# Prologue warm-up length and value-page prefetch point in the sample attention path

A Trainium2 kernel in Tile, reviewed for correctness before it was run.

## The reference

~~~python
import math
import jax, jax.numpy as jnp
from jax import lax
import numpy as np
D_MODEL = 1024
BATCH = 1
SEQ = 512
DEPTH = 1
DEC_BATCH = 8
DEC_SEQ = 4
PAST_LEN = 512
PAGE_SIZE = 128
D_MIX = D_MODEL
H_ATT = 4
ATT_DQ = 64
ATT_KDIM = 2 * ATT_DQ
ATT_DV = D_MIX // 2 // H_ATT
H_ML = 4
ML_DH = D_MIX // 2 // H_ML
FFN_DIM = 2816
NUM_BUCKETS = 32
MAX_DISTANCE = 128
Q_BLOCK = 128
MLSTM_CHUNK = 64
EPS = 1e-6
D_IN = H_ATT * (2 * ATT_KDIM + ATT_DV) + 4 * H_ML * ML_DH + 2 * H_ML
kernel_name = 'hymba_diffattn_mlstm_macaron_step'
def rmsnorm(x, g):
    xf = x.astype(jnp.float32)
    y = xf * lax.rsqrt(jnp.mean(xf * xf, axis=-1, keepdims=True) + EPS)
    return (y * g.astype(jnp.float32)).astype(x.dtype)
def half_ffn(x, g_pre, g_post, w_gate, w_up, w_down):
    h = rmsnorm(x, g_pre)
    u = jax.nn.silu(h @ w_gate) * (h @ w_up)
    return x + 0.5 * rmsnorm(u @ w_down, g_post)
def t5_bucket(rel):
    n = jnp.maximum(rel, 0)
    max_exact = NUM_BUCKETS // 2
    large = max_exact + (jnp.log(jnp.maximum(n, max_exact).astype(jnp.float32) / max_exact)
                         / math.log(MAX_DISTANCE / max_exact) * (NUM_BUCKETS - max_exact)).astype(jnp.int32)
    large = jnp.minimum(large, NUM_BUCKETS - 1)
    return jnp.where(n < max_exact, n, large)
def diff_attention(q, k, v, q_pos, k_pos, rel_bias, lam):
    logits = jnp.einsum('bqhcd,bkhcd->bchqk', q, k, preferred_element_type=jnp.float32) * (ATT_DQ ** -0.5)
    bias = rel_bias[t5_bucket(q_pos[:, None] - k_pos[None, :])].astype(jnp.float32)
    bias = jnp.transpose(bias, (2, 0, 1))
    mask = k_pos[None, :] <= q_pos[:, None]
    logits = jnp.where(mask, logits + bias, -jnp.inf)
    p = jax.nn.softmax(logits, axis=-1)
    a = p[:, 0] - lam * p[:, 1]
    return jnp.einsum('bhqk,bkhd->bqhd', a.astype(v.dtype), v)
def mlstm_chunkwise(q, k, v, ig, fg, C0, n0, m0):
    B, S, H, DK = q.shape
    DV = v.shape[-1]
    L = math.gcd(S, MLSTM_CHUNK)
    nc = S // L
    f32 = jnp.float32
    def chunks(t):
        return t.astype(f32).reshape(B, nc, L, H, -1).transpose(1, 0, 3, 2, 4)
    qc = chunks(q)
    kc = chunks(k) * (DK ** -0.5)
    vc = chunks(v)
    ic = chunks(ig[..., None])[..., 0]
    lfc = jax.nn.log_sigmoid(chunks(fg[..., None])[..., 0])
    causal = jnp.tril(jnp.ones((L, L), dtype=bool))
    def step(carry, xs):
        C, n, m = carry
        qt, kt, vt, it, lf = xs
        b = jnp.cumsum(lf, axis=-1)
        log_d = jnp.where(causal, b[..., :, None] - b[..., None, :] + it[..., None, :], -jnp.inf)
        inter = b + m[..., None]
        m_t = jnp.maximum(inter, jnp.max(log_d, axis=-1))
        d = jnp.exp(log_d - m_t[..., None])
        w_inter = jnp.exp(inter - m_t)
        s = jnp.einsum('bhtd,bhsd->bhts', qt, kt) * d
        num = jnp.einsum('bhts,bhsd->bhtd', s, vt) + w_inter[..., None] * jnp.einsum('bhtd,bhde->bhte', qt, C)
        den = jnp.sum(s, axis=-1) + w_inter * jnp.einsum('bhtd,bhd->bht', qt, n)
        h = num / jnp.maximum(jnp.abs(den), jnp.exp(-m_t))[..., None]
        b_last = b[..., -1]
        log_w = b_last[..., None] - b + it
        m_new = jnp.maximum(b_last + m, jnp.max(log_w, axis=-1))
        ws = jnp.exp(log_w - m_new[..., None])
        fw = jnp.exp(b_last + m - m_new)
        C_new = fw[..., None, None] * C + jnp.einsum('bhs,bhsd,bhse->bhde', ws, kt, vt)
        n_new = fw[..., None] * n + jnp.einsum('bhs,bhsd->bhd', ws, kt)
        return (C_new, n_new, m_new), h
    (C, n, m), h = lax.scan(step, (C0.astype(f32), n0.astype(f32), m0.astype(f32)), (qc, kc, vc, ic, lfc))
    h = h.transpose(1, 0, 3, 2, 4).reshape(B, S, H, DV)
    return h, C, n, m
def token_mix(h, past_k, past_v, C0, n0, m0, rel_bias, lam_init,
              w_in, b_gates, lam_q, lam_k, attn_norm, mlstm_norm, w_out):
    B, S, _ = h.shape
    proj = h @ w_in
    sizes = [H_ATT * ATT_KDIM, H_ATT * ATT_KDIM, H_ATT * ATT_DV,
             H_ML * ML_DH, H_ML * ML_DH, H_ML * ML_DH, H_ML * ML_DH]
    idx = np.cumsum(sizes).tolist()
    q_a, k_a, v_a, q_m, k_m, v_m, o_m, gates = jnp.split(proj, idx, axis=-1)
    q_a = q_a.reshape(B, S, H_ATT, 2, ATT_DQ)
    k_a = k_a.reshape(B, S, H_ATT, 2, ATT_DQ)
    v_a = v_a.reshape(B, S, H_ATT, ATT_DV)
    k_rows = k_a.reshape(B, S, H_ATT, ATT_KDIM)
    if past_k is None:
        P = 0
        k_all, v_all = k_a, v_a
    else:
        P = past_k.shape[1]
        k_all = jnp.concatenate([past_k.reshape(B, P, H_ATT, 2, ATT_DQ).astype(k_a.dtype), k_a], axis=1)
        v_all = jnp.concatenate([past_v.astype(v_a.dtype), v_a], axis=1)
    k_pos = jnp.arange(P + S)
    q_pos = P + jnp.arange(S)
    lam = jnp.exp(jnp.sum(lam_q[0] * lam_k[0])) - jnp.exp(jnp.sum(lam_q[1] * lam_k[1])) + lam_init
    if S > Q_BLOCK and S % Q_BLOCK == 0:
        nb = S // Q_BLOCK
        qb = jnp.swapaxes(q_a.reshape(B, nb, Q_BLOCK, H_ATT, 2, ATT_DQ), 0, 1)
        pb = q_pos.reshape(nb, Q_BLOCK)
        ob = lax.map(lambda a: diff_attention(a[0], k_all, v_all, a[1], k_pos, rel_bias, lam), (qb, pb))
        attn = jnp.swapaxes(ob, 0, 1).reshape(B, S, H_ATT, ATT_DV)
    else:
        attn = diff_attention(q_a, k_all, v_all, q_pos, k_pos, rel_bias, lam)
    attn = (rmsnorm(attn, attn_norm) * (1.0 - lam_init)).reshape(B, S, H_ATT * ATT_DV)
    gates = gates.reshape(B, S, 2, H_ML) + b_gates
    h_m, C, n, m = mlstm_chunkwise(q_m.reshape(B, S, H_ML, ML_DH), k_m.reshape(B, S, H_ML, ML_DH),
                                   v_m.reshape(B, S, H_ML, ML_DH), gates[:, :, 0], gates[:, :, 1], C0, n0, m0)
    h_m = rmsnorm(h_m, mlstm_norm).astype(h.dtype).reshape(B, S, H_ML * ML_DH) * jax.nn.sigmoid(o_m)
    mixed = jnp.concatenate([attn.astype(h.dtype), h_m], axis=-1)
    return mixed @ w_out, k_rows, v_a, C, n, m
def setup_inputs(seed: int = 0) -> dict:
    key = jax.random.key(seed)
    ks = jax.random.split(key, 24)
    n_pages = PAST_LEN // PAGE_SIZE
    n_used = DEC_BATCH * n_pages
    n_phys = n_used + n_used // 4
    def nrm(k, shape, s):
        return jax.random.normal(k, shape, jnp.float32) * s
    x_prompt = nrm(ks[0], (BATCH, SEQ, D_MODEL), 1.0)
    x_sample = nrm(ks[1], (DEC_BATCH, DEC_SEQ, D_MODEL), 1.0)
    cache_k = nrm(ks[2], (DEPTH, n_phys, PAGE_SIZE, H_ATT, ATT_KDIM), 1.0)
    cache_v = nrm(ks[3], (DEPTH, n_phys, PAGE_SIZE, H_ATT, ATT_DV), 1.0)
    state_C = nrm(ks[4], (DEPTH, DEC_BATCH, H_ML, ML_DH, ML_DH), 0.1)
    state_n = nrm(ks[5], (DEPTH, DEC_BATCH, H_ML, ML_DH), 0.1)
    state_m = nrm(ks[6], (DEPTH, DEC_BATCH, H_ML), 1.0)
    page_table = jax.random.permutation(ks[7], n_phys)[:n_used].reshape(DEC_BATCH, n_pages).astype(jnp.int32)
    rel_bias = nrm(ks[8], (NUM_BUCKETS, H_ATT), 0.5)
    norm_gains = 1.0 + nrm(ks[9], (DEPTH, 6, D_MODEL), 0.05)
    ffn_w_gate = nrm(ks[10], (DEPTH, 2, D_MODEL, FFN_DIM), D_MODEL ** -0.5)
    ffn_w_up = nrm(ks[11], (DEPTH, 2, D_MODEL, FFN_DIM), D_MODEL ** -0.5)
    ffn_w_down = nrm(ks[12], (DEPTH, 2, FFN_DIM, D_MODEL), FFN_DIM ** -0.5)
    w_in = nrm(ks[13], (DEPTH, D_MODEL, D_IN), D_MODEL ** -0.5)
    b_i = nrm(ks[14], (DEPTH, 1, H_ML), 0.1)
    b_f = jnp.linspace(3.0, 6.0, H_ML, dtype=jnp.float32)[None, None, :] + nrm(ks[15], (DEPTH, 1, H_ML), 0.1)
    b_gates = jnp.concatenate([b_i, b_f], axis=1)
    lam_q = nrm(ks[16], (DEPTH, 2, ATT_DQ), 0.1)
    lam_k = nrm(ks[17], (DEPTH, 2, ATT_DQ), 0.1)
    attn_norm = 1.0 + nrm(ks[18], (DEPTH, ATT_DV), 0.05)
    mlstm_norm = 1.0 + nrm(ks[19], (DEPTH, ML_DH), 0.05)
    w_out = nrm(ks[20], (DEPTH, D_MIX, D_MODEL), D_MIX ** -0.5)
    return {'x_prompt': x_prompt, 'x_sample': x_sample, 'cache_k': cache_k, 'cache_v': cache_v,
            'state_C': state_C, 'state_n': state_n, 'state_m': state_m, 'page_table': page_table,
            'rel_bias': rel_bias, 'norm_gains': norm_gains, 'ffn_w_gate': ffn_w_gate, 'ffn_w_up': ffn_w_up,
            'ffn_w_down': ffn_w_down, 'w_in': w_in, 'b_gates': b_gates, 'lam_q': lam_q, 'lam_k': lam_k,
            'attn_norm': attn_norm, 'mlstm_norm': mlstm_norm, 'w_out': w_out}
def reference(x_prompt, x_sample, cache_k, cache_v, state_C, state_n, state_m, page_table,
              rel_bias, norm_gains, ffn_w_gate, ffn_w_up, ffn_w_down, w_in, b_gates, lam_q, lam_k,
              attn_norm, mlstm_norm, w_out):
    xp, xs = x_prompt, x_sample
    B, DB = xp.shape[0], xs.shape[0]
    kp_l, vp_l, Cp_l, np_l, mp_l = [], [], [], [], []
    ks_l, vs_l, Cs_l, ns_l, ms_l = [], [], [], [], []
    for l in range(DEPTH):
        g = norm_gains[l]
        lam_init = 0.8 - 0.6 * math.exp(-0.3 * l)
        mix_w = (w_in[l], b_gates[l], lam_q[l], lam_k[l], attn_norm[l], mlstm_norm[l], w_out[l])
        xp = half_ffn(xp, g[0], g[1], ffn_w_gate[l, 0], ffn_w_up[l, 0], ffn_w_down[l, 0])
        xs = half_ffn(xs, g[0], g[1], ffn_w_gate[l, 0], ffn_w_up[l, 0], ffn_w_down[l, 0])
        zC = jnp.zeros((B, H_ML, ML_DH, ML_DH), jnp.float32)
        zn = jnp.zeros((B, H_ML, ML_DH), jnp.float32)
        zm = jnp.zeros((B, H_ML), jnp.float32)
        yp, kp, vp, Cp, npr, mp = token_mix(rmsnorm(xp, g[2]), None, None, zC, zn, zm, rel_bias, lam_init, *mix_w)
        past_k = cache_k[l][page_table].reshape(DB, -1, H_ATT, ATT_KDIM)
        past_v = cache_v[l][page_table].reshape(DB, -1, H_ATT, ATT_DV)
        ys, ksn, vsn, Cs, nsn, msn = token_mix(rmsnorm(xs, g[2]), past_k, past_v, state_C[l], state_n[l], state_m[l],
                                               rel_bias, lam_init, *mix_w)
        xp = xp + rmsnorm(yp, g[3])
        xs = xs + rmsnorm(ys, g[3])
        xp = half_ffn(xp, g[4], g[5], ffn_w_gate[l, 1], ffn_w_up[l, 1], ffn_w_down[l, 1])
        xs = half_ffn(xs, g[4], g[5], ffn_w_gate[l, 1], ffn_w_up[l, 1], ffn_w_down[l, 1])
        kp_l.append(kp); vp_l.append(vp); Cp_l.append(Cp); np_l.append(npr); mp_l.append(mp)
        ks_l.append(ksn); vs_l.append(vsn); Cs_l.append(Cs); ns_l.append(nsn); ms_l.append(msn)
    return (xp, xs,
            jnp.stack(kp_l), jnp.stack(vp_l), jnp.stack(Cp_l), jnp.stack(np_l), jnp.stack(mp_l),
            jnp.stack(ks_l), jnp.stack(vs_l), jnp.stack(Cs_l), jnp.stack(ns_l), jnp.stack(ms_l))
_drawn_inputs = setup_inputs
def setup_inputs(seed=0):
    import zlib
    import numpy as np
    out = dict(_drawn_inputs(seed))
    spreads = {}
    factors = {'lam_q': 8.0, 'lam_k': 15.978, 'mlstm_norm': 2.971, 'attn_norm': 3.76}
    for name, (base, spread) in spreads.items():
        noise = np.random.default_rng([zlib.crc32(name.encode()), seed]).standard_normal(out[name].shape)
        drawn = base * np.exp(spread * noise) if base else spread * noise
        out[name] = __import__('jax').numpy.asarray(drawn.astype(out[name].dtype))
    for name, factor in factors.items():
        out[name] = (out[name] * factor).astype(out[name].dtype)
    return out
~~~

## The kernel before

This version passed the check below.

Parts that the change does not touch are left out, as marked.

~~~python
import math
from contextlib import ExitStack
import numpy as np
import concourse.bass as bass
import concourse.tile as tile
from concourse import mybir
from concourse.bass import IndirectOffsetOnAxis
F32 = mybir.dt.float32
F32R = mybir.dt.float32r
I32 = mybir.dt.int32
AF = mybir.ActivationFunctionType
ALU = mybir.AluOpType
AX = mybir.AxisListType
PSUM = bass.MemoryType.PSUM
D = 1024
SEQ = 512
NB = 8
NT = 4
NS = NB * NT
T = SEQ + NS
HA = 288
HB = T - HA
BLOCKS = (((0, 128), (128, 128), (256, 32)), ((288, 128), (416, 128)))
PAST = 512
PAGE = 128
NPG = PAST // PAGE
H = 4
DH = 128
DQ = 64
FFN = 2816
KT = D // 128
KF = FFN // 128
BAND = slice(128 - NS, 128)
WK = 4
PLAIN = 6
KEEP = 8
LEAD = 3
HALF = T // 2
PRODUCTS = (1, 5, 6, 2, 7, 3, 4)
A_STEPS = 5
KEPT = 3
TAIL = 3
WARM = 10
SETUP = ("t00 t01 t02 t03 t04 h00 h01 a00 h02 w00 a01 t05 h03 a02 t06 t07 m04 h04 w04 w10 d03 h05 a05 m14 "
         "h06 w14 d04 a06 h07 a07 t10 t11 m04 t12 m14 w20 w24 h10 d10 m21 t13 h11 d11 m21 t14 h12 d12 m21 "
         "t15 h13 d13 m21 t16 h14 d14 m21 t17 h15 d15 m21 h16 d16 m21 h17 d17 m21 s01")
NQ = 2
AHEAD = 3
NBK = 32
MAXD = 128
EPS = 1e-6
NEG = -1.0e30
LAM0 = 0.8 - 0.6 * math.exp(-0.3 * 0)
def _bucket(n):
    n = np.maximum(n, 0)
    me = NBK // 2
    ratio = np.maximum(n, me).astype(np.float32) / np.float32(me)
    large = me + (np.log(ratio).astype(np.float32) / np.float32(math.log(MAXD / me))
                  * np.float32(NBK - me)).astype(np.int32)
    return np.where(n < me, n, np.minimum(large, NBK - 1))
class _Pack:
    def __init__(self):
        self.cols = {}
        self.parts = []
        self.w = 0
    def add(self, name, a):
        a = np.asarray(a, np.float32)
        self.cols[name] = (self.w, a.shape[0], a.shape[1])
        self.parts.append((self.w, a))
        self.w += a.shape[1]
    def array(self):
        out = np.zeros((128, self.w), np.float32)
        for o, a in self.parts:
            out[:a.shape[0], o:o + a.shape[1]] = a
        return out
def _constants():
    P = np.arange(128)
    base = _Pack()
    base.add("ident", np.eye(128))
    mix = _Pack()
    mix.add("tri", np.where(P[:, None] <= P[None, :], 0.0, NEG))
    mix.add("pcol", P[:, None])
    h, j, c, t = P // 32, (P % 32) // 8, (P % 8) // 4, P % 4
    cj, ch, ct, cv = P // 32, (P % 16) // 4, P % 4, (P % 32) < 16
    mix.add("sel2", (j[:, None] == cj) & (h[:, None] == ch) & (t[:, None] == ct) & cv)
    mix.add("c0", (c == 0)[:, None])
    mix.add("c1", (c == 1)[:, None])
    hh = np.arange(H)
    mix.add("dmask", (ch[:, None] == hh[None, :]) & cv[:, None])
    s = np.arange(NS)
    mix.add("maskb", P[:, None] % NS // NT == np.arange(NB)[None, :])
    mix.add("maskk", (P[:, None] % NS // NT == np.arange(NB)[None, :]) & (P[:, None] // NS == 1))
    su = _Pack()
    nm = np.zeros((128, 2, NS))
    for g in range(2):
        nm[:, g, :] = np.where((s[None, :] // NT) == (4 * g + j)[:, None], 0.0, NEG)
    su.add("newmask", nm.reshape(128, -1))
    su.add("rows", np.stack([127 - P, (127 - t) * H + h], axis=1))
    sel = np.zeros((36, H, 128))
    for q in range(H):
        sel[q, q] = 1.0
        sel[32 + q, q] = 1.0
    su.add("sel36", sel.reshape(36, -1))
    su.add("mask32", np.where((s[:, None] // NT == s[None, :] // NT) & (s[:, None] <= s[None, :]), 0.0, NEG))
    su.add("lastm", (s[:, None] // NT == s[None, :] // NT) & (s[None, :] % NT == NT - 1))
    su.add("delta", np.repeat(hh[:, None] == hh[None, :], NS, axis=1))
    su.add("rstm", np.tile(s[None, :] % NT != 0, (H, 1)))
    su.add("rsta", np.tile(np.where(s[None, :] % NT == 0, NEG, 0.0), (H, 1)))
    su.add("lampm", np.stack([np.ones(128), -np.ones(128)]))
    i = np.arange(384)
    n = 255 - i
    oh = np.zeros((NBK + 1, 384))
    oh[:NBK] = (_bucket(n)[None, :] == np.arange(NBK)[:, None]) & (n >= 0)[None, :]
    oh[NBK] = np.where(n >= 0, 0.0, NEG)
    su.add("oh", oh)
    return base, mix, su
class _Side:
    def __init__(self):
        self.queues = {}
        self.active = {}
        self.width = {}
    def queue(self, name, width):
        self.queues[name] = []
        self.active[name] = []
        self.width[name] = width
    def add(self, name, gen):
        self.queues[name].append(gen)
    def step(self, *names):
        for name in names or self.queues:
            q, act = self.queues[name], self.active[name]
            while q and len(act) < self.width[name]:
                act.append(q.pop(0))
            for g in list(act):
# ... lines 134 to 159 left out
class _Builder:
# ... lines 161 to 171 left out
    def load_raw(self, src, cols):
        nk = src.shape[1]
        t = self.raw.tile([128, 8, 256], F32, name="raw")
# ... lines 175 to 188 left out
    def w_tiles(self, pool=None):
        return [(pool or self.wt).tile([128, KT, 128], F32R, name=name) for name in ("wh", "wl")]
    def mm3(self, ps, w, xh, xl, k0, first, last):
        nc = self.nc
        for k, (wh, wl) in enumerate(w):
            st = first and k == 0
            sp = k0 + k == last - 1
            nc.tensor.matmul(ps, lhsT=wh, rhs=xh(k0 + k), start=st, stop=False)
# ... lines 197 to 202 left out
    def acc_tile(self, half):
        return self.acc.tile([128, 512], F32, name="acc")[:, 0:self.hw(half)]
    def smp_tile(self, half):
        return self.smp.tile([128, 512], F32, name="smp")[:, 0:self.hw(half)]
    def ps_tile(self):
        return self.aux.tile([128, 512], F32, name="aux")
# ... lines 209 to 219 left out
    def h_tiles(self, half, ffn=False):
        n = self.hw(half)
        pool, name = (self.ha, "ha") if ffn else (self.h8, "h8")
        return [pool.tile([128, KT, HA], F32R, name=name)[:, :, 0:n] for _ in range(2)]
# ... lines 224 to 230 left out
    def h_sums(self, hs, half):
        nc = self.nc
        n = self.hw(half)
        ss = self.tmp.tile([128, HA], F32, name="ssp%d" % half, bufs=1)[:, 0:n]
        for k in range(KT):
            sq = ss if k == 0 else self.tmp.tile([128, HA], F32, name="sq", bufs=3)[:, 0:n]
# ... lines 237 to 241 left out
    def rs(self, hs, half):
        hh, hl, ss, r = hs[half]
        if r is None:
            r = self.rp.tile([128, HA], F32, name="r%d" % half)[:, 0:self.hw(half)]
# ... lines 246 to 248 left out
    def post_tiles(self, pool, name):
        self.yt = [pool.tile([128, KT, HA], F32, name=name)[:, :, 0:self.hw(half)] for half in range(2)]
        self.ssp = [self.tmp.tile([128, HA], F32, name="ssp%d" % half, bufs=1)[:, 0:self.hw(half)] for half in range(2)]
    def post_evac(self, ps, m, half, gi, first, hold=False, x=None, minus=False):
# ... lines 253 to 259 left out
        sq = ss if first else self.tmp.tile([128, HA], F32, name="sqe")[:, 0:self.hw(half)]
# ... lines 261 to 265 left out
    def bridge_rstd(self, half):
        r = self.tmp.tile([128, HA], F32, name="rpost", bufs=1)[:, 0:self.hw(half)]
# ... lines 268 to 293 left out
    def ffn_first(self, li, between=None, lead=None):
        raws = lead or [self.raw.tile([128, 8, 256], F32, name="raw") for _ in range(2)]
        for sub in range(2):
            cs = slice(sub * 128, sub * 128 + 128)
            n = WK if sub == 0 and between else KT
            for k0 in range(0, KT, n):
                for t, w in zip(raws, self.ffn_views(li)):
                    if lead is not None and sub == k0 == 0 and t is raws[0]:
                        continue
                    self.nc.sync.dma_start(out=t[:, k0:k0 + n, cs], in_=w[:, k0:k0 + n, cs])
            if sub == 0 and between:
                between()
        return raws
# ... lines 307 to 320 left out
    def u_tiles(self, li, ctx):
        t = ctx.enter_context(self.tc.tile_pool(name="u%d" % li, bufs=1)).tile([128, 2 * PLAIN, T], F32R, name="u%d" % li)
        return {m: (t[:, 2 * m, :], t[:, 2 * m + 1, :]) for m in range(PLAIN)}
    def right_parts(self, hs, gi, pool, behind):
        nc = self.nc
        X = self.X
# ... lines 327 to 340 left out
    def factors(self, places):
# ... lines 342 to 344 left out
        def parts(p, src):
            place = places[p]
            t[p] = x = place() if callable(place) else place[0].tile([128, 2, WK, HALF], F32R, name=place[1])
# ... lines 348 to 370 left out
    def seven(self, ps, p, w, k0=0, cs=slice(0, 128)):
# ... lines 372 to 374 left out
        for k in range(WK):
            st = k == 0 and p in (1, 5, 2)
            sp = k == WK - 1 and p in (2, 3, 4)
            nc.tensor.matmul(ps, lhsT=wh[:, k0 + k, cs], rhs=high[:, k, :], start=st, stop=False, skip_group_check=True)
            nc.tensor.matmul(ps, lhsT=wh[:, k0 + k, cs], rhs=low[:, k, :], start=False, stop=False, skip_group_check=True)
            self.last_mm = nc.tensor.matmul(ps, lhsT=wl[:, k0 + k, cs], rhs=high[:, k, :], start=False, stop=sp,
                                            skip_group_check=True).ins
    def seven_down(self, w, x0, x1):
        nc = self.nc
        a, b = (self.ps_tile()[:, 0:HALF] for _ in range(2))
        c = self.smp.tile([128, 512], F32, name="smp")[:, 0:HALF]
        p1, p5, u2 = (self.tmp.tile([128, HA], F32, name="sq", bufs=3)[:, 0:HALF] for _ in range(3))
# ... lines 387 to 415 left out
    def quadrants(self, raws, small, put, beside, making):
# ... lines 417 to 424 left out
        for u in range(PLAIN, KF, 2):
# ... lines 426 to 428 left out
            p1, p5, u2 = (small.tile([128, 2, HALF], F32, name=name) for name in ("p1", "p5", "u2"))
            a, b = [], []
            for p in PRODUCTS:
                if u == PLAIN and p == 2:
                    _run(making)
                    loaded = raws(u + 2)
# ... lines 435 to 444 left out
                for r in range(2):
                    if p == 1:
                        a.append(self.acc.tile([128, 512], F32, name="acc")[:, 0:HALF])
                    elif p == 5:
                        b.append(self.ps_tile()[:, 0:HALF])
                    ps = b[r] if p in (5, 3) else self.smp.tile([128, 512], F32, name="smp")[:, 0:HALF] if p == 2 else a[r]
# ... lines 451 to 472 left out
    def ffn(self, li, hs, ws, gpre, gpost, finish, before=None, u=None, lead=None, done=None):
# ... lines 474 to 479 left out
        with ExitStack() as ctx:
            rows = u or self.u_tiles(li, ctx)
            sgs = {}
            def gate_out(pg, m, half, early=False):
                n = self.hw(half)
                sg = self.tmp.tile([128, HA], F32, name="sq", bufs=3)[:, 0:n]
                nc.vector.tensor_tensor(out=sg, in0=pg, in1=self.rs(hs, half), op=ALU.mult)
                if early:
                    t = self.tmp.tile([128, HA], F32, name="sqe")[:, 0:n]
# ... lines 489 to 495 left out
            def upper_out(pu, m, half):
# ... lines 497 to 499 left out
                uu = self.tmp.tile([128, HA], F32, name="rpost", bufs=1)[:, 0:self.hw(half)]
# ... lines 501 to 528 left out
            for k in range(WK):
                if k == 1 and not lead:
                    lead_out()
                for g in second:
# ... lines 533 to 553 left out
            factors = tc.tile_pool(name="t%d" % li, bufs=3)
            making = self.right_parts(hs, gpre, factors.__enter__(), behind)
            more = tc.tile_pool(name="more%d" % li, bufs=1)
# ... lines 557 to 574 left out
            def raws(m):
                g = self.raw.tile([128, 8, 256], F32, name="raw")
                u = self.X.tiles[1].rearrange("p k t -> p (k t)")[:, 0:2048].rearrange("p (k m) -> p k m", k=KT)
                if (m - PLAIN) % 4 == 0:
                    u = small.tile([128, 8, 256], F32, name="rawx")
# ... lines 580 to 583 left out
            def pair(pool, name):
                return pool.tile([128, 2, 2, T], F32R, name=name)
# ... lines 586 to 596 left out
            late = ctx.enter_context(tc.tile_pool(name="late%d" % li, bufs=1))
# ... lines 598 to 601 left out
            own = [self.h8.tile([128, 2, WK, HALF], F32R, name="h8") for _ in range(2)]
# ... lines 603 to 605 left out
            last_x = late.tile([128, tail - 2, T], F32, name="x%d" % li)
            if li == 1:
                self.short = late.tile([NS, D], F32, name="short")
# ... lines 609 to 612 left out
            def tiles(m):
                cs = slice(m * 128, m * 128 + 128)
                r = self.raw.tile([128, 16, 128], F32, name="raw")
# ... lines 616 to 657 left out
            x = late.tile([128, 2, T], F32, name="late%d_1" % li)
# ... lines 659 to 670 left out
            for i in range(1, tail):
                w = list(tiles(KT - 1 - i))
                _take(finish, A_STEPS * i // (tail - 1) - A_STEPS * (i - 1) // (tail - 1))
                product(KT - 1 - i, (1,), w, li == 1 and i == tail - 1)
            next(finish)
    def next_h(self, gi, weights, take):
# ... lines 677 to 691 left out
    def memory(self):
        nc, tc, ec = self.nc, self.tc, self.ctx.enter_context
        self.per = ec(tc.tile_pool(name="per", bufs=1))
        self.h8 = ec(tc.tile_pool(name="h8", bufs=4))
        self.raw = ec(tc.tile_pool(name="raw", bufs=2))
        self.wt = ec(tc.tile_pool(name="wt", bufs=3))
        self.tmp = ec(tc.tile_pool(name="tmp", bufs=2))
        self.rp = ec(tc.tile_pool(name="rp", bufs=1))
        self.acc = ec(tc.tile_pool(name="accp", bufs=3, space=PSUM))
        self.aux = ec(tc.tile_pool(name="auxp", bufs=3, space=PSUM))
        self.smp = ec(tc.tile_pool(name="smpp", bufs=2, space=PSUM))
        per = self.per
        self.xp = ec(tc.tile_pool(name="xp", bufs=1))
        self.X = _Halves(self.x_tile(0), self.x_tile(1))
        self.base = per.tile([128, self.cb.w], F32, name="base")
        self.ident = self.base[:, 0:128]
        self.gain = per.tile([128, 48], F32, name="gain")
        self.ones = per.tile([128, 128], F32, name="ones")
        nc.vector.memset(self.ones, 1.0)
        self.eps = per.tile([128, 1], F32, name="eps")
        nc.vector.memset(self.eps, EPS)
    def x_tile(self, i, shape=(128, WK, T), dtype=F32):
        return self.xp.tile(list(shape), dtype, name="X%d" % i)
    def setup(self):
# ... lines 716 to 721 left out
        early = self.tc.tile_pool(name="early", bufs=1)
        pool = early.__enter__()
        xt = pool.tile([128, 5, D], F32, name="xt")
        gt = pool.tile([48, 128], F32, name="gt")
        nc.scalar.dma_start(out=self.base, in_=self.i["c_base"])
        nc.scalar.dma_start(out=gt, in_=self.i["norm_gains"][0].rearrange("g (k p) -> (g k) p", p=128))
        raws = [self.raw.tile([128, 8, 256], F32, name="raw") for _ in range(2)]
# ... lines 729 to 739 left out
        gp = self.smp.tile([128, 512], F32, name="smp")
        for _ in range(WARM):
            nc.tensor.matmul(gp[:, 0:128], lhsT=self.ones, rhs=self.ones, start=True, stop=True)
        gp = self.ps_tile()
# ... lines 744 to 750 left out
        def turn(half, k):
            c0 = half * HA
            ps = self.acc_tile(0) if half == 0 and k in (3, 4) else self.ps_tile()
            for b, (t0, n) in enumerate(BLOCKS[half]):
                nc.tensor.transpose(ps[:, t0 - c0:t0 - c0 + n], xt[0:n, 3 * half + b, k * 128:k * 128 + 128],
# ... lines 756 to 801 left out
    def mix_consts(self, mp, gk):
        nc = self.nc
        i = self.i
        self.mc = mp.tile([128, self.cm.w], F32, name="mixc")
        nc.sync.dma_start(out=self.mc, in_=i["c_mix"])
        w = self.cs.cols["oh"][0]
        sc = gk.tile([128, w], F32, name="setupc")
        nc.sync.dma_start(out=sc, in_=i["c_setup"][:, 0:w])
        lq = gk.tile([2, 2, DQ], F32, name="lq")
        nc.gpsimd.dma_start(out=lq[:, 0, :], in_=i["lam_q"][0])
        nc.gpsimd.dma_start(out=lq[:, 1, :], in_=i["lam_k"][0])
        self.hg = mp.tile([128, 2], F32, name="hg")
        nc.gpsimd.dma_start(out=self.hg[:, 0:1], in_=i["attn_norm"].rearrange("o d -> d o"))
        nc.gpsimd.dma_start(out=self.hg[:, 1:2], in_=i["mlstm_norm"].rearrange("o d -> d o"))
        pt = gk.tile([128, NB * NPG], I32, name="pt")
# ... lines 817 to 826 left out
        rows = gk.tile([128, 2], I32, name="rows")
        nc.vector.tensor_copy(out=rows, in_=scv("rows"))
        self.strip = mp.tile([128, H, 256], F32, name="strip")
# ... lines 830 to 832 left out
        self.shift = gk.tile([128, 256], F32, name="shift")
# ... lines 834 to 836 left out
        lp = gk.tile([2, DQ], F32, name="lp")
        le = gk.tile([2, 1], F32, name="le")
# ... lines 839 to 844 left out
        self.nlam = mp.tile([128, 1], F32, name="nlam")
        nc.vector.tensor_scalar(out=self.nlam, in0=ps[:, 0:1], scalar1=-1.0, scalar2=-LAM0, op0=ALU.mult, op1=ALU.add)
        self.lamsel = mp.tile([128, 1], F32, name="lamsel")
# ... lines 848 to 850 left out
        ptf = gk.tile([128, NB * NPG], F32, name="ptf")
        nc.vector.tensor_copy(out=ptf, in_=pt)
        nc.vector.tensor_scalar(out=ptf, in0=ptf, scalar1=float(PAGE), scalar2=mcv("pcol"), op0=ALU.mult, op1=ALU.add)
        self.idx = mp.tile([128, NB * NPG], I32, name="idx")
        nc.vector.tensor_copy(out=self.idx, in_=ptf)
    def bias_new(self, mp):
        self.sbias = mp.tile([128, 128], F32, name="sbias")
        self.nc.vector.tensor_copy(out=self.sbias, in_=self.shift[:, 0:128])
        self.sbnew = mp.tile([128, 2, NS], F32, name="sbnew")
# ... lines 860 to 864 left out
    def gate_weights(self):
        nc = self.nc
        win = self.i["w_in"][0].rearrange("(k p) m -> p k m", p=128)
        raw = self.rp.tile([128, 8, 8], F32, name="raw_gates")
        nc.sync.dma_start(out=raw, in_=win[:, :, 28 * 128:28 * 128 + 8])
        w = []
        wh = self.wt.tile([128, KT, 128], F32R, name="wh")
# ... lines 872 to 892 left out
    def gates(self, mp, gk, ig, lf):
# ... lines 894 to 896 left out
        bg = gk.tile([H, 2], F32, name="bg")
        nc.gpsimd.dma_start(out=bg, in_=i["b_gates"][0].rearrange("a h -> h a"))
        m0 = gk.tile([H, NB], F32, name="m0")
# ... lines 900 to 902 left out
        e = gk.tile([H, T], F32, name="e")
# ... lines 904 to 908 left out
        m = gk.tile([H, T], F32, name="m")
# ... lines 910 to 912 left out
        S = slice(SEQ, T)
# ... lines 914 to 916 left out
        d0 = gk.tile([H, NS], F32, name="d0")
        d1 = gk.tile([H, NS], F32, name="d1")
# ... lines 919 to 921 left out
        t8 = gk.tile([H, NB], F32, name="t8")
# ... lines 923 to 926 left out
        ml = gk.tile([H, NB], F32, name="ml")
        nc.vector.tensor_copy(out=ml, in_=m[:, S].rearrange("h (b t) -> h b t", b=NB)[:, :, NT - 1])
        nc.gpsimd.dma_start(out=self.o["m_sample"][0].rearrange("b h -> h b"), in_=ml)
        row_r = gk.tile([H, T], F32, name="row_r")
        w = gk.tile([H, T], F32, name="row_w")
# ... lines 932 to 941 left out
        ce = gk.tile([36, T], F32, name="ce")
# ... lines 943 to 945 left out
        self.rw = mp.tile([128, 2, SEQ], F32R, name="rw")
# ... lines 947 to 951 left out
        self.sel36 = mp.tile([128, H, 128], F32R, name="sel36")
# ... lines 953 to 961 left out
        self.ccol = mp.tile([128, 4, H], F32, name="ccol")
        nc.vector.tensor_copy(out=self.ccol, in_=pv[:, :, 0:H])
        self.ecol = mp.tile([128, 4, H], F32, name="ecol")
        nc.vector.tensor_copy(out=self.ecol, in_=pv[:, :, 32:32 + H])
        cs = gk.tile([NS, H], F32, name="ccols")
        nc.vector.tensor_copy(out=cs, in_=ps[0:NS, 144:144 + H])
        ex = gk.tile([H, 3, H, NS], F32, name="ex")
        dl = self.scv("delta").rearrange("a (h t) -> a h t", h=H)
        es = gk.tile([H, NS], F32, name="es")
# ... lines 971 to 983 left out
        self.sw = mp.tile([128, H, NS], F32, name="sw")
        nc.vector.tensor_copy(out=self.sw, in_=ps[:, 128:256].rearrange("p (h t) -> p h t", h=H))
        self.ecs = mp.tile([128, 1], F32, name="ecs")
        nc.vector.tensor_copy(out=self.ecs, in_=ps[:, 256:257])
        ds = gk.tile([NS, H, NS], F32, name="ds0")
# ... lines 989 to 992 left out
        self.ds = mp.tile([128, H, NS], F32, name="ds")[BAND]
        nc.scalar.copy(out=self.ds, in_=ds)
        wl_ = gk.tile([NS, H, NS], F32, name="wlast")
        nc.vector.tensor_tensor(out=wl_, in0=ds, in1=self.scv("lastm").unsqueeze(1).to_broadcast([NS, H, NS]), op=ALU.mult)
        self.wss = mp.tile([128, H], F32, name="wss")[BAND]
        nc.vector.tensor_reduce(out=self.wss, in_=wl_, axis=AX.X, op=ALU.add)
        nst = gk.tile([NS, 128], F32, name="nst")
# ... lines 1000 to 1002 left out
        self.ncol = mp.tile([128, NS], F32, name="ncol")
# ... lines 1004 to 1033 left out
    def attn_head(self, h, k, v, side):
        nc = self.nc
        hd = self.hd
        kt = hd.tile([128, 4, 128], F32, name="kt")
        vt = hd.tile([128, 4, 132], F32, name="vt")
# ... lines 1039 to 1056 left out
    def key_parts(self, k):
        nc = self.nc
        self.ks = [self.pg.tile([128, 528], F32R, name="cs", bufs=2)[:, 0:SEQ] for _ in range(2)]
# ... lines 1060 to 1063 left out
    def query_parts(self, q):
        nc = self.nc
        self.qt = qt = self.pg.tile([128, 4, 128], F32R, name="vb", bufs=1)
# ... lines 1067 to 1073 left out
    def attn_block(self, h, qb, q, k, vt):
# ... lines 1075 to 1077 left out
        if qb == 0:
            self.key_parts(k)
            self.query_parts(q[:, 0:n])
            yield
        P = []
        z = wk.tile([128, 6], F32, name="z", bufs=6)
        for c in range(2):
            ps = self.ps_tile()
            for a in range(2):
                nc.tensor.matmul(ps[:, 0:n], lhsT=self.qt[:, 2 * a + c, :], rhs=self.ks[c][:, 0:n],
                                 start=a == 0, stop=a == 1)
            L = wk.tile([128, 512], F32, name="L", bufs=5)
            f = max(n - 256, 0)
            strip = self.strip[:, h, :]
            if f:
                nc.vector.tensor_tensor_reduce(L[:, 0:f], ps[:, 0:f], strip[:, 0:1].to_broadcast([128, f]), 1.0, -3.0e38,
                                               ALU.add, ALU.max, z[:, 4 + c:5 + c])
            nc.vector.tensor_tensor_reduce(L[:, f:n], ps[:, f:n], strip[:, 256 - n + f:256], 1.0,
                                           z[:, 4 + c:5 + c] if f else -3.0e38, ALU.add, ALU.max, z[:, c:c + 1])
            nc.vector.tensor_scalar_mul(z[:, c:c + 1], z[:, c:c + 1], -1.0)
            nc.scalar.activation(out=L[:, 0:n], in_=L[:, 0:n], func=AF.Exp, bias=z[:, c:c + 1],
                                 accum_out=z[:, 2 + c:3 + c])
            P.append(L)
        self.blocks_left -= 1
        if qb < 3:
            self.query_parts(q[:, n:n + 128])
        nc.vector.reciprocal(out=z[:, 2:4], in_=z[:, 2:4])
        nc.vector.tensor_tensor(out=z[:, 3:4], in0=z[:, 3:4], in1=self.nlam, op=ALU.mult)
        nc.vector.tensor_scalar(out=P[1][:, 0:n], in0=P[1][:, 0:n], scalar1=z[:, 3:4], scalar2=None, op0=ALU.mult)
        nc.vector.scalar_tensor_tensor(out=P[0][:, 0:n], in0=P[0][:, 0:n], scalar=z[:, 2:3], in1=P[1][:, 0:n],
                                       op0=ALU.mult, op1=ALU.add)
        yield
        yield
        ps = self.ps_tile()
        for kb in range(qb + 1):
            nc.tensor.transpose(ps[:, kb * 128:kb * 128 + 128], P[0][:, kb * 128:kb * 128 + 128], self.ident)
        aT = wk.tile([128, 512], F32, name="aT", bufs=2)
        nc.scalar.copy(out=aT[:, 0:n], in_=ps[:, 0:n])
        yield
        po = self.ps_tile()
        for kb in range(qb + 1):
            nc.tensor.matmul(po[:, 0:128], lhsT=aT[:, kb * 128:kb * 128 + 128], rhs=vt[:, kb, 0:128],
                             start=kb == 0, stop=kb == qb)
        y = wk.tile([128, 128], F32, name="y", bufs=3)
        nc.scalar.activation(out=y, in_=po[:, 0:128], func=AF.Square, accum_out=z[:, 4:5])
        self.rstd_act(z[:, 4:5], DH, z[:, 4:5])
        nc.vector.tensor_scalar(out=y, in0=po[:, 0:128], scalar1=z[:, 4:5], scalar2=None, op0=ALU.mult)
        yield
        self.head_out(y, self.X[:, h, qb * 128:qb * 128 + 128], 0)
    def attn_samples(self):
        nc = self.nc
        wk = self.wk
        caches = [self.i[n][0].rearrange("n p h d -> (n p) (h d)") for n in ("cache_k", "cache_v")]
        def page(which, b, pg):
            t = self.pg.tile([128, 512], F32, name="pgin", bufs=7)
            nc.gpsimd.indirect_dma_start(out=t[:, 0:512], out_offset=None, in_=caches[which],
                                         in_offset=IndirectOffsetOnAxis(ap=self.idx[:, b * NPG + pg:b * NPG + pg + 1], axis=0))
            return t[:, 0:512]
        vtok = self.mp.tile([128, H, 128], F32, name="vas_tok")
        nc.gpsimd.memset(vtok, 0.0)
        todo = [(g, 2 * p + e, j) for g in range(2) for p in range(NPG // 2) for j in range(4) for e in range(2)]
        ahead = [page(0, 4 * g + j, pg) for g, pg, j in todo[:AHEAD]]
        dm = self.mcv("dmask")
        for g in range(2):
            lg = self.smp.tile([128, 512], F32, name="smp")
            todo_scores = []
            def scores(p, j, kT):
                for h in range(H):
                    nc.tensor.matmul(lg[32 * h:32 * h + 32, p * 256:p * 256 + 256], lhsT=self.qz[:, 4 * g + j, h, :],
                                     rhs=kT[:, h, :], start=j == 0, stop=j == 3, tile_position=(0, 32 * h))
            for p in range(NPG // 2):
                for j in range(4):
                    kT = self.pg.tile([128, H, 256], F32, name="pgT", bufs=3)
                    for e in range(2):
                        kp = ahead.pop(0)
                        i = todo.index((g, 2 * p + e, j)) + AHEAD
                        if i < len(todo):
                            ahead.append(page(0, 4 * todo[i][0] + todo[i][2], todo[i][1]))
                        ps = self.smp.tile([128, 512], F32, name="smp")
                        for h in range(H):
                            nc.tensor.transpose(ps[:, h * 128:h * 128 + 128], kp[:, h * 128:h * 128 + 128], self.ident)
                        nc.scalar.copy(out=kT[:, :, e * 128:e * 128 + 128], in_=ps.rearrange("p (h k) -> p h k", h=H))
                    if len(todo_scores) == 2:
                        while todo_scores:
                            scores(*todo_scores.pop(0))
                    todo_scores.append((p, j, kT))
                    if p == 1 and j == 1:
                        vps = [page(1, 4 * g + jj, 0) for jj in range(4)]
                    yield
            if g == 0:
                while self.new_keys < H:
                    yield
                for src, dst, name in ((self.vas, vtok, "v_sample"), (self.kas, None, "k_sample")):
                    ps = self.smp.tile([128, 512], F32, name="smp")
                    for h in range(H):
                        nc.tensor.transpose(ps[0:NS, h * 128:h * 128 + 128], src[:, h, :], self.ident)
                    if dst is None:
                        dst = self.pg.tile([128, H, 256], F32, name="pgT", bufs=3)[:, :, 0:128]
                    dst = dst[BAND]
                    nc.scalar.copy(out=dst, in_=ps[0:NS, :].rearrange("p (h d) -> p h d", h=H))
                    nc.gpsimd.dma_start(out=self.o[name][0].rearrange("b t h d -> (b t) h d"), in_=dst)
                    yield
            ln = self.smp.tile([128, 512], F32, name="smp")
            while todo_scores:
                scores(*todo_scores.pop(0))
            for j in range(4):
                for h in range(H):
                    nc.tensor.matmul(ln[32 * h:32 * h + 32, 0:NS], lhsT=self.qz[:, 4 * g + j, h, :], rhs=self.kas[:, h, :],
                                     start=j == 0, stop=j == 3, tile_position=(0, 32 * h))
            Ls = self.pg.tile([128, PAST + NS], F32, name="Ls", bufs=1)
            z = wk.tile([128, 6], F32, name="z", bufs=6)
            f = PAST - 128
            nc.vector.tensor_tensor_reduce(Ls[:, 0:f], lg[:, 0:f], self.sbias[:, 0:1].to_broadcast([128, f]), 1.0, -3.0e38,
                                           ALU.add, ALU.max, z[:, 3:4])
            nc.vector.tensor_tensor_reduce(Ls[:, f:PAST], lg[:, f:PAST], self.sbias, 1.0, z[:, 3:4], ALU.add, ALU.max, z[:, 0:1])
            nc.vector.tensor_tensor_reduce(Ls[:, PAST:PAST + NS], ln[:, 0:NS], self.sbnew[:, g, :], 1.0, z[:, 0:1],
                                           ALU.add, ALU.max, z[:, 1:2])
            nc.vector.tensor_scalar_mul(z[:, 1:2], z[:, 1:2], -1.0)
            nc.scalar.activation(out=Ls, in_=Ls, func=AF.Exp, bias=z[:, 1:2], accum_out=z[:, 2:3])
            nc.vector.reciprocal(out=z[:, 2:3], in_=z[:, 2:3])
            nc.vector.tensor_tensor(out=z[:, 2:3], in0=z[:, 2:3], in1=self.lamsel, op=ALU.mult)
            s2 = self.pg.tile([128, 128], F32, name="s2", bufs=1)
            nc.vector.tensor_scalar(out=s2, in0=self.mcv("sel2"), scalar1=z[:, 2:3], scalar2=None, op0=ALU.mult)
            yield
            ps = self.smp.tile([128, 512], F32, name="smp")
            for pg in range(NPG):
                nc.tensor.matmul(ps[:, pg * 128:pg * 128 + 128], lhsT=Ls[:, pg * 128:pg * 128 + 128], rhs=s2,
                                 start=True, stop=True)
            aT = self.pg.tile([128, 512], F32, name="saT", bufs=1)
            nc.scalar.copy(out=aT, in_=ps)
            ps2 = self.smp.tile([128, 512], F32, name="smp")
            nc.tensor.matmul(ps2[:, 0:128], lhsT=Ls[:, PAST + NS - 128:PAST + NS], rhs=s2, start=True, stop=True)
            an = self.pg.tile([128, 128], F32, name="san", bufs=1)
            nc.gpsimd.memset(an, 0.0)
            nc.scalar.copy(out=an[BAND], in_=ps2[BAND, 0:128])
            yield
            po = self.smp.tile([128, 512], F32, name="smp")
            for j in range(4):
                sj = slice(32 * j, 32 * j + 32)
                nc.tensor.matmul(po[sj, :], lhsT=an[:, sj], rhs=vtok, start=True, stop=False, tile_position=(0, 32 * j))
            for pg in range(NPG):
                for j in range(4):
                    sj = slice(32 * j, 32 * j + 32)
                    nc.tensor.matmul(po[sj, :], lhsT=aT[:, pg * 128 + 32 * j:pg * 128 + 32 * j + 32], rhs=vps[j],
                                     start=False, stop=pg == NPG - 1, tile_position=(0, 32 * j))
                if pg < NPG - 1:
                    vps = [page(1, 4 * g + j, pg + 1) for j in range(4)]
                if g == 0:
                    yield
                yield
            y = wk.tile([128, 128], F32, name="y", bufs=3)
            nc.vector.tensor_scalar(out=y, in0=po[:, 0:128], scalar1=dm[:, 0:1], scalar2=None, op0=ALU.mult)
            for h in range(1, H):
                nc.vector.scalar_tensor_tensor(out=y, in0=po[:, h * 128:h * 128 + 128], scalar=dm[:, h:h + 1], in1=y,
                                               op0=ALU.mult, op1=ALU.add)
            y2 = wk.tile([128, 128], F32, name="y", bufs=3)
            nc.scalar.activation(out=y2, in_=y, func=AF.Square, accum_out=z[:, 4:5])
            self.rstd_act(z[:, 4:5], DH, z[:, 4:5])
            nc.vector.tensor_scalar(out=y, in0=y, scalar1=z[:, 4:5], scalar2=None, op0=ALU.mult)
            yield
            ps = self.smp.tile([128, 512], F32, name="smp")
            nc.tensor.transpose(ps[:, 0:128], y, self.ident)
            src = ps[:, 0:128].rearrange("p (j x) -> p j x", j=4)[:, :, 0:16].rearrange("p j (h t) -> p h j t", h=H)
            dst = self.X[:, 0:H, SEQ + 16 * g:SEQ + 16 * g + 16].rearrange("p h (j t) -> p h j t", j=4)
            nc.vector.tensor_scalar(out=dst, in0=src, scalar1=self.hg[:, 0:1], scalar2=None, op0=ALU.mult)
            yield
    def ml_norm(self, num, den, e, n, z):
        nc = self.nc
        nc.scalar.activation(out=z[:, 0:1], in_=den, func=AF.Abs)
        nc.vector.tensor_tensor(out=z[:, 0:1], in0=z[:, 0:1], in1=e, op=ALU.max)
        nc.vector.reciprocal(out=z[:, 0:1], in_=z[:, 0:1])
        y = self.wk.tile([128, 128], F32, name="y", bufs=3)
        nc.scalar.activation(out=y, in_=num, func=AF.Square, scale=z[:, 0:1], accum_out=z[:, 1:2])
# ... lines 1251 to 1253 left out
    def ml_head(self, h, q, k, v):
        nc = self.nc
        hd, wk = self.hd, self.wk
        kt = hd.tile([128, 4, 128], F32, name="kt")
        vt = hd.tile([128, 4, 132], F32, name="vt")
# ... lines 1259 to 1261 left out
        E = wk.tile([128, 512], F32, name="L", bufs=5).rearrange("p (c t) -> p c t", c=4)
# ... lines 1263 to 1270 left out
        qw = wk.tile([128, 512], F32, name="L", bufs=5)
        nc.vector.tensor_tensor(out=qw[:, 128:512], in0=q[:, 128:512], in1=bw[:, 128:512], op=ALU.mult)
        fw = wk.tile([128, 4], F32, name="fw")
# ... lines 1274 to 1285 left out
        C = None
        last = None
        for c in range(4):
# ... lines 1289 to 1291 left out
            Cn = wk.tile([128, 132], F32, name="C")
# ... lines 1293 to 1301 left out
            z = wk.tile([128, 6], F32, name="z", bufs=6)
# ... lines 1303 to 1306 left out
            C = Cn
# ... lines 1308 to 1311 left out
        if h == H - 1:
            ps = self.ps_tile()
            nc.tensor.transpose(ps[0:H, 0:128], self.nnew[:, NS:NS + H], self.ident)
            nst = wk.tile([128, 128], F32, name="y", bufs=3)[0:H, :]
            nc.vector.tensor_copy(out=nst, in_=ps[0:H, 0:128])
            nc.gpsimd.dma_start(out=self.o["n_prompt"][0, 0], in_=nst)
    def ml_state(self):
        nc = self.nc
        sC = self.i["state_C"][0]
        for h in range(H):
            for q2 in range(2):
                C = self.pg.tile([128, 4, 132], F32, name="cs", bufs=2)
# ... lines 1324 to 1327 left out
    def ml_sample_head(self, h):
# ... lines 1329 to 1373 left out
        for q2 in range(2):
            C = ahead[q2]
            vb = self.pg.tile([128, 4, 128], F32R, name="vb", bufs=1)
# ... lines 1377 to 1392 left out
    def ml_sample_end(self):
        nc = self.nc
        z = self.wk.tile([128, 6], F32, name="z", bufs=6)
# ... lines 1396 to 1405 left out
        nst = self.wk.tile([128, 128], F32, name="y", bufs=3)[0:NS, :]
# ... lines 1407 to 1426 left out
    def mix(self, hs, ws, gpost, finish, before):
# ... lines 1428 to 1442 left out
        with ExitStack() as ctx:
            ec = ctx.enter_context
            mp = self.mp = ec(tc.tile_pool(name="mixp", bufs=1))
            hdp = tc.tile_pool(name="hd", bufs=2, side="right")
            self.hd = hdp.__enter__()
            gkp = tc.tile_pool(name="gk", bufs=1)
# ... lines 1449 to 1451 left out
            def tile_of(name):
                return self.hd.tile([128, T], F32, name=name)
# ... lines 1454 to 1462 left out
            with gkp as gk:
                side.add("prep", self.mix_consts(mp, gk))
                side.step()
                ig = gk.tile([H, T], F32, name="ig")
                lf = gk.tile([H, T], F32, name="lf")
                k, v = tile_of("k"), tile_of("v")
                w = [weight() for _ in range(3)]
                def gate_rows(ps, half):
                    r, sl = self.rs(hs, half), self.cols(half)
                    low = self.tmp.tile([128, HA], F32, name="sqe")[0:36, 0:self.hw(half)]
# ... lines 1473 to 1498 left out
            self.wk = ec(tc.tile_pool(name="wk", bufs=2))
            self.pg = ec(tc.tile_pool(name="pg", bufs=2))
            self.qz = mp.tile([128, NB, H, 32], F32, name="qz")
            nc.gpsimd.memset(self.qz, 0.0)
            self.kas = mp.tile([128, H, NS], F32, name="kas")
            self.vas = mp.tile([128, H, NS], F32, name="vas")
            self.sm = mp.tile([128, 3, H, NS], F32, name="sm")
            nc.gpsimd.memset(self.sm, 0.0)
            self.qwm = mp.tile([128, NB, 56], F32, name="qwm")
            nc.gpsimd.memset(self.qwm, 0.0)
            self.sv = mp.tile([128, 132], F32, name="vs")
            nc.gpsimd.memset(self.sv, 0.0)
            nc.gpsimd.memset(self.sv[0:NS, 128:130], 1.0)
            self.kr = mp.tile([128, 128], F32R, name="kr")
            nc.gpsimd.memset(self.kr.bitcast(F32), 0.0)
            self.vr = mp.tile([128, 128], F32R, name="vr")
            nc.gpsimd.memset(self.vr.bitcast(F32), 0.0)
            self.pw = mp.tile([128, 152], F32, name="pw")
            nc.gpsimd.memset(self.pw, 0.0)
            self.nsb = mp.tile([128, 132], F32, name="nsb")
            self.nnew = mp.tile([128, NS + H], F32, name="nnew")
# ... lines 1520 to 1543 left out
            ogs = mp.tile([128, H, NS], F32, name="ogs")
# ... lines 1545 to 1561 left out
            yp = tc.tile_pool(name="y8", bufs=2, side="right")
# ... lines 1563 to 1597 left out
        self.ha = self.ctx.enter_context(tc.tile_pool(name="ha1", bufs=4))
        with tc.tile_pool(name="wt2", bufs=KT - KEPT) as pool:
# ... lines 1600 to 1610 left out
    def final(self):
# ... lines 1612 to 1614 left out
        xt = [self.h8.tile([128, 2, D], F32, name="h8") for _ in range(2)]
# ... lines 1616 to 1627 left out
        def turn(i, kk, last):
            t0, n, _ = blocks[1][i]
            ps = self.ps_tile() if i else self.smp.tile([128, 512], F32, name="smp")
# ... lines 1631 to 1658 left out
        rt = self.tmp.tile([128, 2], F32, name="rt")
        sums = [self.acc.tile([128, 512], F32, name="acc")[:, 0:1] for _ in range(2)]
# ... lines 1661 to 1672 left out
    def build(self):
        self.memory()
        hs2, ws2, fin = self.next_h(2, self.mix_weights(), 3)
        with ExitStack() as ctx:
            self.ha = ctx.enter_context(self.tc.tile_pool(name="ha0", bufs=4))
# ... lines 1678 to 1686 left out
_INS = ['x_prompt', 'x_sample', 'cache_k', 'cache_v', 'state_C', 'state_n', 'state_m', 'page_table', 'rel_bias',
        'norm_gains', 'ffn_w_gate', 'ffn_w_up', 'ffn_w_down', 'w_in', 'b_gates', 'lam_q', 'lam_k', 'attn_norm',
        'mlstm_norm', 'w_out']
_OUTS = [('y_prompt', (1, SEQ, D)), ('y_sample', (NB, NT, D)),
# ... lines 1691 to 1694 left out
def kernel(**inputs):
# ... lines 1696 to 1702 left out
    for name, a in data.items():
        arrays[f"in_{name}_dram"] = a
        ins[name] = nc.dram_tensor(f"in_{name}_dram", a.shape, mybir.dt.from_np(a.dtype), kind="ExternalInput").ap()
    for i, (name, shape) in enumerate(_OUTS):
        outs[name] = nc.dram_tensor(f"out_{i}_dram", shape, F32, kind="ExternalOutput").ap()
# ... lines 1708 to 1713 left out
~~~

## The change

The change tunes two timings. `WARM` grows from 10 to 15, so the tensor engine runs more throwaway matmuls while the first inputs are still loading and is more likely to be at full clock when the transposes start. In `attn_samples`, the first four value pages of each group are requested one step later, after `j == 2` of the second key pass. The key pages therefore keep the gather queue a little longer, and the value pages occupy their slots for less time before use. The arithmetic is meant to be unchanged.

~~~diff
--- before.py
+++ after.py
@@ -39,9 +39,9 @@
 PRODUCTS = (1, 5, 6, 2, 7, 3, 4)
 A_STEPS = 5
 KEPT = 3
 TAIL = 3
-WARM = 10
+WARM = 15
 SETUP = ("t00 t01 t02 t03 t04 h00 h01 a00 h02 w00 a01 t05 h03 a02 t06 t07 m04 h04 w04 w10 d03 h05 a05 m14 "
          "h06 w14 d04 a06 h07 a07 t10 t11 m04 t12 m14 w20 w24 h10 d10 m21 t13 h11 d11 m21 t14 h12 d12 m21 "
          "t15 h13 d13 m21 t16 h14 d14 m21 t17 h15 d15 m21 h16 d16 m21 h17 d17 m21 s01")
 NQ = 2
@@ -1160,9 +1160,9 @@
                     if len(todo_scores) == 2:
                         while todo_scores:
                             scores(*todo_scores.pop(0))
                     todo_scores.append((p, j, kT))
-                    if p == 1 and j == 1:
+                    if p == 1 and j == 2:
                         vps = [page(1, 4 * g + jj, 0) for jj in range(4)]
                     yield
             if g == 0:
                 while self.new_keys < H:
~~~

## The check

The check is the build for the chip, then a run in the instruction-level simulator with its race detector on. The run must end, and the outputs must be finite and agree with the reference within bounds. The ways it can end:

A. it passes
B. a data race: two accesses to the same memory (SBUF, PSUM or DRAM) that nothing orders, a PSUM bank conflict among them
C. a semaphore race: a wait that different increments can meet, or an increment or clear that is not ordered with a wait and can change what the wait sees
D. deadlock or hang: instructions wait on each other for ever, whether the build finds the cycle, the simulator stops, or the run times out
E. NaN or inf turns up in an output or on the way
F. wrong values: finite, but they differ from the reference by more than the check allows
G. a read of memory that was never written or still holds another tile's data, or an access out of bounds
H. the build refuses the kernel: no space, an operand or instruction that the hardware rules do not allow, or a check of the builder such as low-precision accumulation
I. the chip stops the program with an error

## The review, before the run

**Slots of `pgin` (bufs=7).** Only `page()` writes this tag, and `AHEAD` is 3. Number the key pages K0 to K31 in `todo` order. Step n pops Kn and requests K(n+3).

For g=0, `p == 1 and j == 2` ends at n=13, so K16 has already been requested. Once K13's transposes are done, K14, K15 and K16 are live. Adding the four value pages makes exactly 7.

K17, requested at n=14, then needs K14's slot. K14 is freed by its four transposes, which need only an `smp` slot and `ident`, so they do not depend on the K17 gather. K18 waits on K15 in the same way.

The old point, after n=11, held K12 to K14 plus four, which is also 7, and K15 then waited on K12. The peak and the kind of wait are the same, and the value pages are held for two fewer key pages.

**g=1 tail.** At n=28 the index is 31, so K31 is the last request. At n=29 the index is 32 and nothing is appended. After `j == 2`, K30, K31 and four value pages are live: 6 slots. The g=0 page-3 value tiles are read by the last `po` matmuls before g=1 begins, so they are not left holding slots.

**Later value pages.** `vps = [page(1, 4 * g + j, pg + 1) ...]` follows the four matmuls that read the old `vps`. K16 to K18 plus four gives 7 in g=0, and each new gather waits on a matmul already issued. This is unchanged.

**Definition of `vps`.** The branch fires exactly once per g, since `p` is 0 or 1 and `j` runs 0 to 3. It runs before the `yield` of that step. The first use is in the `for pg in range(NPG)` loop, after the whole key loop, so g=1 cannot use g=0's list. The batch index `4 * g + jj` and page 0 are unchanged.

**`pgT` (bufs=3).** Pending scores are flushed when two are queued. Two kT tiles remain after j=3, and the `k_sample` staging tile is the third. The change does not touch this.

**PSUM `smp` (bufs=2).** From its first score matmuls on, `lg` holds one slot in the key loop and each transpose `ps` takes the other. `ln` comes after the last transposes and takes the second. Score groups stay ordered: (0,2) and (0,3) are flushed at p=1, j=0, before (1,0) opens with `start=j == 0`. The heads write separate 32-partition quadrants. The moved gather touches no PSUM.

**GPSIMD queue order.** The value gathers now come before K17 and K18 instead of before K15 to K18. Nothing that frees K14 or K15 waits on a later GPSIMD item. The `an` memset and the sample-key stores come later in the code. Tile derives the gather-to-transpose, gather-to-matmul and slot-reuse waits from the accesses, so a different order yields different waits, not missing ones.

**The wait on `new_keys`.** `while self.new_keys < H: yield` can hold all 7 `pgin` slots for some time. No other generator writes this tag, so the producers of `kas` and `vas` are not blocked by it. The same was true before.

**Warm-up.** `range(WARM)` repeats `matmul(gp[:, 0:128], lhsT=self.ones, rhs=self.ones, start=True, stop=True)`. `ones` is written by the memset in `memory()`. The output is 128 columns in one bank, every matmul opens and closes its own group, and one engine writes in order. `gp` is then rebound to `ps_tile()`. Five more passes change no value and take no extra slot. The PSUM page of the Trainium skill says a `first_mm` matmul overwrites, so repeats leave the same data.

**Numerics and reads.** No operand, index, shape or dtype changes. Every page tile is fully written by its gather before it is read.

**Least trusted place.** The exact fit of 3 + 4 = 7 in `pgin`, where one more live page would matter. The count closes at both g values.

Chances: A 95%, B 1%, C 0.5%, D 1.5%, E 0.3%, F 0.5%, G 0.5%, H 0.5%, I 0.2%.

Forecast: A

## The result

The version passed the check. It also gave the right result on a Trainium2 chip.

## An earlier try

An earlier version of this change deadlocked:

~~~text
DeadlockException: Deadlock detected!
Tile h8_8821 (needed by I-8823, InstTensorCopy from kernel.py::1571) is waiting for a slot of tag 'h8' (without tag= or offset=, a tile's tag is its name) of pool 'h8' (bufs=4); all of that tag's slots are held by h8_4319, h8_4320, h8_4626, h8_4627.
Tile vt_6682 (needed by I-6683, InstMemset from kernel.py::1260) is waiting for a slot of tag 'vt' (without tag= or offset=, a tile's tag is its name) of pool 'hd' (bufs=2); all of that tag's slots are held by vt_6023, vt_6249.
Tile cs_7282 (needed by I-7283, InstDMACopy from kernel.py::1325) is waiting for a slot of tag 'cs' (without tag= or offset=, a tile's tag is its name) of pool 'pg' (bufs=2); all of that tag's slots are held by cs_6760, cs_6761.
Tile vb_7195 (needed by I-7196, InstTensorCopy from kernel.py::1070) is waiting for a slot of tag 'vb' (without tag= or offset=, a tile's tag is its name) of pool 'pg' (bufs=1); all of that tag's slots are held by vb_6932.
[cut]
~~~

From that version to this one:

~~~diff
--- before.py
+++ after.py
@@ -1073,19 +1073,18 @@
                                         op=ALU.subtract)
     def attn_block(self, h, qb, q, k, vt):
         nc = self.nc
         wk = self.wk
         n = (qb + 1) * 128
         if qb == 0:
             self.key_parts(k)
             self.query_parts(q[:, 0:n])
             yield
-            yield
         P = []
         z = wk.tile([128, 6], F32, name="z", bufs=6)
         for c in range(2):
             ps = self.ps_tile()
             for a in range(2):
                 nc.tensor.matmul(ps[:, 0:n], lhsT=self.qt[:, 2 * a + c, :], rhs=self.ks[c][:, 0:n],
                                  start=a == 0, stop=a == 1)
             L = wk.tile([128, 512], F32, name="L", bufs=5)
             f = max(n - 256, 0)
~~~

## Which parts matter

Each of these was run through the same check:

- the change without its part at lines 43 to 43 (from `WARM = 10`) of the kernel before: passed the check
- the change without its part at lines 1164 to 1164 (from `if p == 1 and j == 1:`) of the kernel before: passed the check

## Why

The version passes the check and gives the right result on a Trainium2 chip. Each part also passes with the other taken out, so neither part needs the other in order to hold.

**Moved gather, slots.** The four value pages come from `t = self.pg.tile([128, 512], F32, name="pgin", bufs=7)`. `AHEAD` is 3, so in group 0 the key pages K14, K15 and K16 have been requested but not yet transposed when the step `p == 1 and j == 2` ends. Four value pages make seven.

The next key page, K17, is an eighth request. In code order it comes after K14's gather and before K14's transposes, because `ahead.append(...)` precedes them. K17 waits for K14's slot. The transposes that free it need K14's own gather, `self.ident` and an `smp` slot, and none of these depends on K17. So the wait runs one way. At the old place K15 waited for K12 in the same way.

In group 1 the lookahead runs out, which leaves K30, K31 and four value pages, or six tiles.

**Moved gather, data.** The branch is reached once in each group, since `p` takes 0 and 1 and `j` takes 0 to 3. It still lies before the first use, `rhs=vps[j]`, and its arguments `page(1, 4 * g + jj, 0)` are the same. Tile derives the waits from the accesses, so the later place changes when a page is fetched and not which page is read.

**Steps.** The gather moves from before one `yield` to before a later one, and the change adds or removes no `yield`. The earlier try shows why this counts. It differs from the passing version only by one extra `yield` in `attn_block`, after `self.key_parts(k)` and `self.query_parts(q[:, 0:n])`, and it deadlocked. That `yield` sits between the writes of the `cs` and `vb` tiles and the matmuls that read them as `self.ks[c]` and `self.qt`.

In the message the holders `cs_6760` and `cs_6761` come before the waiter `cs_7282`, and `vb_6932` comes before `vb_7195`. The adjacent numbers of the two `cs` holders fit the pair made in one list in `key_parts`, which is an inference. Both tags are shared with the memory-cell work: `ml_state` takes `cs`, and `ml_sample_head` takes the single `vb` slot.

**Warm-up.** Every extra pass is `nc.tensor.matmul(gp[:, 0:128], lhsT=self.ones, rhs=self.ones, start=True, stop=True)`. It writes the same columns of the same tile, on the one engine that runs matmuls, and from a constant. `gp` is then rebound by `gp = self.ps_tile()`. No slot, value or step is added.

**Slips that would break it.** None of these was run.
- A condition that is never true, such as `j == 4`, would leave `vps` undefined in group 0.
- `AHEAD = 7` would let unread key pages of group 1 hold slots that group 0's value pages need. Those keys are freed only by transposes whose `smp` tiles come after group 0's `po` and its last `ps` in code order, so the wait could close on itself.

**Not settled.** The message is cut, so the full cycle of the earlier try is not shown. Whether the extra `yield` would deadlock with `WARM = 10` or `j == 1` was not run. The driver of the side queues is partly left out, so the slots of `h8`, `vt`, `cs` and `vb` cannot be counted here; for these the passing runs decide.

## On a chip

The chip run already gave the right result, but nothing shown says whether either part saves time. The TensorE page of the Trainium skill describes the clock gate's activity window as free-running and the warm-up as a span of time rather than a count of matmuls, so 15 passes need not reach full clock at the same point in every run.

## The review in hindsight

The forecast was right. The deciding step was following K17 past the full pool: "K14 is freed by its four transposes, which need only an `smp` slot and `ident`, so they do not depend on the K17 gather." That turns a full pool into a one-way wait. The count for group 1 and the single firing of the branch covered the other group and the definition of `vps`.

One statement is loose. The review named as least trusted "the exact fit of 3 + 4 = 7 in `pgin`, where one more live page would matter". Its own count shows K17 as an eighth request that merely waits. The safety comes from the direction of the wait and not from the fit.

A second gap concerns D. The review noted that the branch runs before its step's `yield`, but never stated that the number of `yield`s is unchanged. The earlier try shows that one extra `yield` in `attn_block` is enough to deadlock over `cs`, `vb`, `vt` and `h8`, tags that the review did not discuss. The diff alone shows that no `yield` is added, removed or moved, and one line would have said so.

## What to carry to other kernels

When work is interleaved by generators, check first whether a change adds, removes or moves a `yield`: here one extra `yield` between writing tiles and reading them was the whole difference between a deadlock and a pass. When a prefetch moves, count the live tiles of its tag at the new place, then ask, for each later request that must wait, whether what frees the slot it needs depends in turn on that request; if it does, the full pool is a deadlock.
